# A change to a kernel

A Trainium2 kernel in raw Bass. Each change is traced through the code before it is run; then its result is given, and at the end why.

## The inputs

From the reference program:

~~~python
D_MODEL = 2048
BATCH = 1
SEQ = 256
DEPTH = 1
CHUNK = 64
Q_BLOCK = 128
MEM_LEN = 256
EPS = 1e-6
CONV_WIDTH = 1024
SHORT_CONV_K = 3
DIFF_HEADS = 8
DIFF_QK_DIM = 64
DIFF_V_DIM = 2 * DIFF_QK_DIM
DIFF_QK_WIDTH = DIFF_HEADS * 2 * DIFF_QK_DIM
DIFF_WIDTH = DIFF_HEADS * DIFF_V_DIM
CROSS_HEADS = 4
CROSS_HEAD_DIM = 256
CROSS_WIDTH = CROSS_HEADS * CROSS_HEAD_DIM
N_BRANCH = 3
D_FF = 5632
FFN_CONV_K = 3
IN_SPLITS = (CONV_WIDTH, CONV_WIDTH, CONV_WIDTH, DIFF_QK_WIDTH, DIFF_QK_WIDTH, DIFF_WIDTH, CROSS_WIDTH)
IN_WIDTH = sum(IN_SPLITS)
IN_OFFSETS = tuple(int(o) for o in np.cumsum(IN_SPLITS)[:-1])
kernel_name = "hybrid_gated_conv_diffattn_memxattn_block"
_drawn_inputs = setup_inputs
def setup_inputs(seed: int = 0) -> dict:
    key = jax.random.key(seed)
    ks = jax.random.split(key, 26)
    def nrm(k, shape, scale):
        return jax.random.normal(k, shape, jnp.float32) * scale
    def gain(k, shape):
        return 1.0 + 0.05 * jax.random.normal(k, shape, jnp.float32)
    L, D = DEPTH, D_MODEL
    return {
        "x": nrm(ks[0], (BATCH, SEQ, D), 1.0),
        "mem": nrm(ks[1], (BATCH, MEM_LEN, D), 1.0),
        "g_mix_pre": gain(ks[2], (L, D)),
        "w_in": nrm(ks[3], (L, D, IN_WIDTH), D ** -0.5),
        "w_gate": nrm(ks[4], (L, D, N_BRANCH * D), D ** -0.5),
        "b_gate": nrm(ks[5], (L, N_BRANCH * D), 0.02),
        "conv_w": nrm(ks[6], (L, SHORT_CONV_K, CONV_WIDTH), SHORT_CONV_K ** -0.5),
        "w_conv_out": nrm(ks[7], (L, CONV_WIDTH, D), CONV_WIDTH ** -0.5),
        "lambda_q1": nrm(ks[8], (L, DIFF_QK_DIM), 0.1),
        "lambda_k1": nrm(ks[9], (L, DIFF_QK_DIM), 0.1),
        "lambda_q2": nrm(ks[10], (L, DIFF_QK_DIM), 0.1),
        "lambda_k2": nrm(ks[11], (L, DIFF_QK_DIM), 0.1),
        "g_diff_sub": gain(ks[12], (L, DIFF_V_DIM)),
        "w_diff_out": nrm(ks[13], (L, DIFF_WIDTH, D), DIFF_WIDTH ** -0.5),
        "g_mem": gain(ks[14], (L, D)),
        "w_mem_kv": nrm(ks[15], (L, D, 2 * CROSS_WIDTH), D ** -0.5),
        "w_cross_out": nrm(ks[16], (L, CROSS_WIDTH, D), CROSS_WIDTH ** -0.5),
        "w_o": nrm(ks[17], (L, D, D), D ** -0.5),
        "g_mix_post": gain(ks[18], (L, D)),
        "g_ffn_pre": gain(ks[19], (L, D)),
        "w_up": nrm(ks[20], (L, D, 2 * D_FF), D ** -0.5),
        "ffn_conv_w": nrm(ks[21], (L, FFN_CONV_K, 2 * D_FF), FFN_CONV_K ** -0.5),
        "w_down": nrm(ks[22], (L, D_FF, D), D_FF ** -0.5),
        "g_ffn_post": gain(ks[23], (L, D)),
    }
def setup_inputs(seed=0):
    import zlib
    import numpy as np
    out = dict(_drawn_inputs(seed))
    spreads = {}
    factors = {'b_gate': 8.0, 'lambda_k1': 8.0, 'lambda_q2': 8.0, 'g_mem': 8.0}
    for name, (base, spread) in spreads.items():
        noise = np.random.default_rng([zlib.crc32(name.encode()), seed]).standard_normal(out[name].shape)
        drawn = base * np.exp(spread * noise) if base else spread * noise
        out[name] = __import__('jax').numpy.asarray(drawn.astype(out[name].dtype))
    for name, factor in factors.items():
        out[name] = (out[name] * factor).astype(out[name].dtype)
    return out
~~~

## The kernel

This version passes the check below. Parts that the changes do not touch are left out, as marked.

~~~python
from contextlib import ExitStack
import concourse.bass as bass
from concourse import mybir
F32 = mybir.dt.float32
F32R = mybir.dt.float32r
ALU = mybir.AluOpType
ACT = mybir.ActivationFunctionType
AX = mybir.AxisListType
P = 128
NT = 2
TOK = NT * P
CW = 512
BPC = CW // P
KB = 2
RING = 4
EPS = 1e-6
LAMBDA_INIT = 0.8 - 0.6 * 1.0
AHEAD = 1
def build_block_kernel(nc, x, mem, g_mix_pre, w_in, w_gate, b_gate, conv_w, w_conv_out,
                       lambda_q1, lambda_k1, lambda_q2, lambda_k2, g_diff_sub, w_diff_out,
                       g_mem, w_mem_kv, w_cross_out, w_o, g_mix_post,
                       g_ffn_pre, w_up, ffn_conv_w, w_down, g_ffn_post, out):
    D = x.shape[2]
    CONV = conv_w.shape[2]
    FF = w_down.shape[1]
    CROSS = w_cross_out.shape[1]
    DIFF = w_diff_out.shape[1]
    DH, DQK = 8, 64
    CH, CHD = 4, CROSS // 4
    DK = D // P
    HK = CONV // P
    FK = FF // P
    NCH = D // CW
    NUP = FF // CW
    GATE_OF = (0, 2, 1)
# ... lines 36 to 40 left out
    NP = len(proj)
    turned = [p for p in proj if p[0] in ("mk", "xq", "cv", "cb", "dq", "dk")]
    TI = {p: k for k, p in enumerate(turned)}
    X_PREP = [(1, 7), (2, 7), (3, 7), (4, 5)]
    CROSS_STEP = 7
    T_MERGE = len(turned)
    T_UP = T_MERGE + NCH
    CB = DK // KB
    OB = HK // KB
    DB = FK // KB
    DBV = -(-DB // RING) * RING
    SB = CB + OB
    N_BR = NP * CB
    N_O = N_BR + 3 * NCH * SB
    N_UP = N_O + NCH * CB
    N_DN = N_UP + 2 * NUP * CB
    E_BR = NP // 2
    E_O = E_BR + 3 * NCH
    E_UP = E_O + NCH // 2
    E_DN = E_UP + NUP
    with ExitStack() as ctx:
        def sem(name):
            return ctx.enter_context(nc.semaphore(name))
        K = 1024
        base = -(-nc.sbuf_base // 32) * 32
        CONST, CONST_SIZE = 48 * K, 3 * K + 512
        RA = CONST + CONST_SIZE
        RB = RA + 32 * K
        RD = RB + 32 * K
        RC = RD + 76 * K
        ctx.enter_context(nc.sbuf_tensor("arena", [P, (RC + 16 * K) // 4], F32))
        def at(name, offset, shape, dt=F32):
            return nc.alloc_sbuf_tensor_at(name, shape, dt, offset=base + offset)
        raw = [at(f"raw{s}", 4 * K * s, [P, KB, CW]) for s in range(RING)]
        w_hi = [at(f"w_hi{s}", 16 * K + 4 * K * s, [P, KB, CW], F32R) for s in range(RING)]
        w_lo = [at(f"w_lo{s}", 32 * K + 4 * K * s, [P, KB, CW], F32R) for s in range(RING)]
# ... lines 77 to 85 left out
        ident = const("ident", [P, P])
        NV = 2 * DK + 3 * HK + 1
        gmem_v = const("gmem_v", [P, DK])
# ... lines 89 to 95 left out
        sq_mem = const("sq_mem", [P, NT])
# ... lines 97 to 124 left out
        memT_hi = at("memT_hi", RB, [P, DK, TOK], F32R)
        memT_lo = at("memT_lo", RB + 16 * K, [P, DK, TOK], F32R)
# ... lines 127 to 132 left out
        mem_sb = at("mem_sb", RC, [P, NT, D])
# ... lines 134 to 174 left out
        down_junk = at("down_junk", RB + 104 * K, [P, CW])
        PS = ctx.enter_context(nc.psum_tensor("PS", [P, 8, CW], F32))
        ACC = [PS[:, 0:2, :], PS[:, 2:4, :]]
        TURN = PS[:, 4:6, :].rearrange("p b (c t) -> p (b c) t", t=TOK)
        SCORE = PS[:, 6:8, :]
        SCORE_T = PS[:, 6:8, :].rearrange("p b (c t) -> p (b c) t", t=TOK)
        mem_in = [sem(f"mem_in{g}") for g in range(NCH)]
        x_in = [sem(f"x_in{g}") for g in range(NCH)]
        gmem_in, vec_in, lam_in, up_rows_in = (sem(n) for n in ("gmem_in", "vec_in", "lam_in", "up_rows_in"))
        bias_in, xres_in, gpost_in, glast_in = (sem(n) for n in ("bias_in", "xres_in", "gpost_in", "glast_in"))
        raw_in = [sem(f"raw_in{s}") for s in range(RING)]
        stream_pace = sem("stream_pace")
        norm_pace = sem("norm_pace")
        hi_ready = sem("hi_ready")
        lo_ready = sem("lo_ready")
        block_done = sem("block_done")
        evacuated = [sem("evacuated0"), sem("evacuated1")]
        ident_ready, zero_ready, const_turned, const_ready = (sem(n) for n in ("ident_ready", "zero_ready", "const_turned", "const_ready"))
        prep_turned, prep_hi, prep_lo = (sem(n) for n in ("prep_turned", "prep_hi", "prep_lo"))
        squares = sem("squares")
        rms_ready = sem("rms_ready")
        rms_mean = sem("rms_mean")
        lam_mul, lam_dot, lam_e, lam_ready = (sem(n) for n in ("lam_mul", "lam_dot", "lam_e", "lam_ready"))
        turned_done = sem("turned_done")
        turned_read = sem("turned_read")
# ... lines 200 to 210 left out
        block = ctx.enter_context(nc.Block())
        def cols(w, k0, c0):
            return w[0, k0 * P:(k0 + KB) * P, bass.ds(c0, CW)].rearrange("(c p) n -> p c n", p=P)
        def down_landed(j, i):
            per_chunk = len(range(i % RING, DB, RING))
            return 4 * N_DN + 16 * (j * per_chunk + i // RING + 1)
        @block.sync
        def _(sp):
            def load(n, i, w, k0, c0):
                if not isinstance(n, int) or n + i >= RING:
                    sp.wait_ge(lo_ready, n + i - RING + 1)
                    if not isinstance(n, int):
                        sp.sem_inc(stream_pace, 1)
                sp.dma_start(raw[i % RING][:], cols(w, k0, c0)).then_inc(raw_in[i % RING], 16)
            def constants():
                for dst, src in ((vec_rows[0:DK, :], g_mix_pre[0].rearrange("(b p) -> b p", p=P)),
                                 (vec_rows[DK:2 * DK, :], g_ffn_pre[0].rearrange("(b p) -> b p", p=P)),
                                 (vec_rows[2 * DK:2 * DK + 3 * HK, :], conv_w[0].rearrange("k (b p) -> (k b) p", p=P)),
                                 (vec_rows[2 * DK + 3 * HK:NV, :], g_diff_sub)):
                    sp.dma_start(dst, src).then_inc(vec_in, 16)
                sp.dma_start(up_rows[0:2 * FK, :, :], ffn_conv_w[0].rearrange("k (b p) -> b k p", p=P)).then_inc(up_rows_in, 16)
                for n, l in enumerate((lambda_q1, lambda_k1, lambda_q2, lambda_k2)):
                    sp.dma_start(lam_rows[:, n, :], l[0].partition_broadcast(P)).then_inc(lam_in, 16)
            for c, (name, half) in enumerate(proj):
                for i in range(CB):
                    if c == 0 and i < NCH:
                        sp.dma_start(mem_sb[:, :, i * CW:(i + 1) * CW],
                                     mem[0, :, i * CW:(i + 1) * CW].rearrange("(t p) n -> p t n", p=P)).then_inc(mem_in[i], 16)
                    if name == "mk":
                        load(c * CB, i, w_mem_kv, i * KB, half * CW)
                    elif name == "mv":
                        load(c * CB, i, w_mem_kv, i * KB, CROSS + half * CW)
                    else:
                        load(c * CB, i, w_in, i * KB, in_cols[name] + half * CW)
                    if c == 0 and i == NCH - 1:
                        constants()
                    if c == 0 and i >= NCH:
                        g = i - NCH
                        sp.dma_start(x_sb[:, :, g * CW:(g + 1) * CW],
                                     x[0, :, g * CW:(g + 1) * CW].rearrange("(t p) n -> p t n", p=P)).then_inc(x_in[g], 16)
            def branch_step(r, j):
                q = NCH * r + j
                n = N_BR + SB * q
                for i in range(CB):
                    load(n, i, w_gate, i * KB, GATE_OF[r] * D + j * CW)
                    if r == 1 and isinstance(j, int) and i in (5, 7):
                        t = (5, 7).index(i)
                        sp.wait_ge(block_done, N_BR + SB * NCH)
                        sp.dma_start(x_res[:, t, :], x[0, t * P:(t + 1) * P, :]).then_inc(xres_in, 16)
                    if i == 4:
                        sp.wait_ge(evacuated[0], E_BR + q)
                        if not isinstance(q, int):
                            sp.sem_inc(stream_pace, 1)
                        sp.dma_start(bias_bc[:], b_gate[0, bass.ds(GATE_OF[r] * D + j * CW, CW)].partition_broadcast(P)).then_inc(bias_in, 16)
                for i in range(OB):
                    load(n, CB + i, (w_conv_out, w_cross_out, w_diff_out)[r], i * KB, j * CW)
            for r in range(3):
                branch_step(r, 0)
                if r == 2:
                    sp.wait_ge(block_done, N_BR + SB * 2 * NCH)
                    sp.dma_start(g_post[:], g_mix_post[0, :].partition_broadcast(P)).then_inc(gpost_in, 16)
                with sp.Fori(1, NCH) as j:
                    branch_step(r, j)
# ... lines 274 to 281 left out
            def down_chunk(j):
                for i in range(DB):
                    load(N_DN + DBV * j, i, w_down, i * KB, j * CW)
                    if i == 6 and isinstance(j, int):
                        sp.wait_ge(block_done, N_DN)
                        sp.dma_start(g_last[:], g_ffn_post[0, :].partition_broadcast(P)).then_inc(glast_in, 16)
# ... lines 288 to 304 left out
            def rms(dst, sums, width):
                nc.gpsimd.tensor_scalar(mean_sq[:], sums, 1.0 / width, EPS, ALU.mult, ALU.add).then_inc(rms_mean, 1)
                rms_count[0] += 1
                pool.wait_ge(rms_mean, rms_count[0])
                nc.gpsimd.tensor_tensor(dst, mean_sq[:], minus_half[:], ALU.pow).then_inc(rms_ready, 1)
                pool.wait_ge(rms_ready, rms_count[0])
# ... lines 311 to 337 left out
        def _(act):
# ... lines 339 to 341 left out
            nc.scalar.activation(table_warm[:], minus_half[:], ACT.Exp)
            def split(n, i, landed=None, inc=1):
                act.wait_ge(raw_in[i % RING], 4 * n + 16 * (i // RING + 1) if landed is None else landed)
                if not isinstance(n, int) or n + i >= RING:
                    act.wait_ge(block_done, n + i - RING + 1)
                nc.scalar.activation(w_hi[i % RING][:], raw[i % RING][:], ACT.Copy).then_inc(hi_ready, inc)
            def prepare(G, g, src, gains, dst):
                act.wait_ge(prep_turned, G + 1)
                for b in range(BPC):
                    last = nc.scalar.activation(dst[:, BPC * g + b, :], src[:, b, :], ACT.Copy,
                                                scale=gains[:, BPC * g + b:BPC * g + b + 1])
                    if b % KB == KB - 1:
                        last.then_inc(prep_hi, 1)
            def row_squares(n, src, dst, t):
                if n:
                    act.wait_ge(squares, n)
                nc.scalar.activation(junk_wide[:], src[:, t, :], ACT.Square, accum_out=dst[:, t:t + 1]).then_inc(squares, 1)
            def evacuate(c, n_end, dst, scale):
                act.wait_ge(block_done, n_end)
                for t in range(NT):
                    last = nc.scalar.activation(dst[:, t, :], ACC[c % 2][:, t, :], ACT.Copy, scale=scale[:, t:t + 1])
                last.then_inc(evacuated[c % 2], 1)
            def after_projection(c):
                name, half = proj[c]
                s = slice(half * CW, (half + 1) * CW)
                n_end = (c + 1) * CB
                if c == 0:
                    act.wait_ge(rms_ready, 1)
                if c == 4:
                    act.wait_ge(rms_ready, 2)
                if name == "mv":
                    evacuate(c, n_end, mv_tok[:, :, s], r_mem)
                elif name == "dv":
                    evacuate(c, n_end, v_tok[:, :, s], r_x)
                elif name == "cc":
                    if half:
                        act.wait_ge(evacuated[(c - 1) % 2], (c - 1) // 2 + 1)
                    evacuate(c, n_end, cc_sb, r_x)
                elif name != "cv":
                    if TI[proj[c]]:
                        act.wait_ge(turned_done, TI[proj[c]])
                    evacuate(c, n_end, stage, r_mem if name == "mk" else r_x)
            def first_tap(k, dst, taps):
                act.wait_ge(turned_done, k + 1)
                for b in range(BPC):
                    last = nc.scalar.activation(dst[:, b, :], TURN[:, b, :], ACT.Copy, scale=taps[b])
                last.then_inc(tap0, 1)
            def cross_exp(h):
                act.wait_ge(x_top, h + 1)
                for t in range(NT):
                    last = nc.scalar.activation(p_cross[:, t, :], PS[:, 6, t * TOK:(t + 1) * TOK], ACT.Exp,
                                                bias=neg_top[:, 0, t:t + 1], scale=CHD ** -0.5,
                                                accum_out=psum_e[:, 0, t:t + 1])
                last.then_inc(x_exp, 1)
            act.wait_ge(const_ready, 1)
            prepare(0, 0, TURN, gmem_v, memT_hi)
            for c, (name, half) in enumerate(proj):
                for i in range(CB):
                    split(c * CB, i)
                    if i == 3 and c:
                        after_projection(c - 1)
                    if c == 0 and i in (1, 3, 5):
                        g = (i + 1) // 2
                        prepare(g, g, (TURN, SCORE_T)[g % 2], gmem_v, memT_hi)
                    if c == 0 and i >= 6:
                        row_squares(i - 6, mem_sb, sq_mem, i - 6)
                    if (c, i) in X_PREP:
                        g = X_PREP.index((c, i))
                        if g == 0:
                            act.wait_ge(const_ready, 3)
                        prepare(NCH + g, g, SCORE_T, g_pre_v, hT_hi)
                    if c == 1 and i in (4, 5):
                        if i == 4:
                            for g in range(NCH):
                                act.wait_ge(x_in[g], 16)
                        row_squares(i - 2, x_sb, sq_x, i - 4)
                    if c == 1 and i == 6:
                        act.wait_ge(lam_dot, 1)
# ... lines 420 to 424 left out
                    if i == 6 and c and proj[c - 1][0] == "cb":
                        hp = proj[c - 1][1]
                        act.wait_ge(turned_read, TI[proj[c - 1]] + 1)
                        nc.scalar.activation(y_conv_hi[:, BPC * hp:BPC * (hp + 1), :], y_tmp[:], ACT.Copy).then_inc(yconv_hi, 1)
                    h = c - CROSS_STEP
                    if 0 <= h < CH:
                        if i == 4:
                            cross_exp(h)
                        if i == 7:
                            act.wait_ge(x_pT, h + 1)
                            nc.scalar.activation(p_crossT[:], PS[:, 7, :].rearrange("p (a b) -> p a b", a=NT), ACT.Copy).then_inc(x_pT_sb, 1)
                        if i == 7:
                            act.wait_ge(x_oT, h + 1)
                            nc.scalar.activation(y_cross_hi[:, 2 * h:2 * h + 2, :],
                                                 PS[:, 6, :].rearrange("p (a b) -> p a b", a=2), ACT.Copy).then_inc(x_hi, 1)
            def merge_hi(j):
                act.wait_ge(turned_done, T_MERGE + j + 1)
                nc.scalar.activation(mixT_hi[:, bass.ds(BPC * j, BPC), :], TURN, ACT.Copy, scale=0.5).then_inc(mix_hi, 1)
            def branch_step(r, j, jp):
                q = NCH * r + j
                n = N_BR + SB * q
                for i in range(SB):
                    split(n, i)
                    if i == 3 and isinstance(q, int) and q == 0:
                        after_projection(NP - 1)
                    if i == 5 and r == 2 and jp is not None:
                        merge_hi(jp)
                    if r < 2:
                        if i == 4:
                            act.wait_ge(d_top, q + 1)
                            for t, (s0, s1) in enumerate(((0, P), (P, 3 * P))):
                                for m in range(2):
                                    last = nc.scalar.activation(p_diff[:, m, s0:s1], SCORE[:, m, s0:s1], ACT.Exp,
                                                                bias=neg_top[:, t, m:m + 1], scale=DQK ** -0.5,
                                                                accum_out=psum_e[:, t, m:m + 1])
                            last.then_inc(d_exp, 1)
                        if i == 7:
                            act.wait_ge(d_aT, q + 1)
                            nc.scalar.activation(a_diffT[:], PS[:, 4, 0:3 * P], ACT.Copy).then_inc(d_aT_sb, 1)
                        if i == 8:
                            act.wait_ge(d_o, q + 1)
                            for t in range(NT):
                                last = nc.scalar.activation(o_diff[:, t, :], PS[:, 5, t * P:(t + 1) * P], ACT.Square,
                                                            accum_out=sq_o[:, t:t + 1])
                            last.then_inc(d_sq, 1)
                        if i == 11:
                            act.wait_ge(d_oT, q + 1)
                            nc.scalar.activation(y_diff_hi[:, bass.ds(q, 1), :], PS[:, 4, 0:TOK].rearrange("p (a t) -> p a t", a=1), ACT.Copy,
                                                 scale=g_sub[:, 0:1]).then_inc(d_hi, 1)
                    if i == 11:
                        act.wait_ge(evacuated[0], E_BR + q + 1)
                        act.wait_ge(evacuated[1], E_BR + q)
                        nc.scalar.activation(gate_tanh[:], gate_pre[:], ACT.Tanh, scale=0.5).then_inc(gate_ready, 1)
# ... lines 478 to 495 left out
            def up_evacuate(k, n_end, parity):
                act.wait_ge(turned_done, k)
                act.wait_ge(block_done, n_end)
                for t in range(NT):
                    last = nc.scalar.activation(up_stage[:, t, :], ACC[parity][:, t, :], ACT.Copy, scale=r_h2[:, t:t + 1])
                last.then_inc(evacuated[parity], 1)
            def up_first_tap(k, dst, blk):
                act.wait_ge(turned_done, k + 1)
                for b in range(BPC):
                    last = nc.scalar.activation(dst[:, b, :], TURN[:, b, :], ACT.Copy, scale=up_taps[:, 2, bass.ds(blk + b, 1)])
                last.then_inc(tap0, 1)
# ... lines 507 to 546 left out
            def down_squares(jp):
                act.wait_ge(block_done, N_DN + DBV * (jp + 1))
                for t in range(NT):
                    act.wait_ge(down_sq, AHEAD + NT * jp + t)
                    nc.scalar.activation(down_junk[:], PS[:, bass.ds(NT * jp + t, 1), :].rearrange("p a n -> p (a n)"), ACT.Square,
                                         accum_out=sq_part2[:, t, bass.ds(jp, 1)]).then_inc(down_sq, 1)
# ... lines 553 to 563 left out
        @block.vector
        def _(dve):
            def split(n, i, inc=1):
                dve.wait_ge(hi_ready, n + i + 1)
                nc.vector.tensor_tensor(w_lo[i % RING][:], raw[i % RING][:], w_hi[i % RING][:].bitcast(F32),
                                        ALU.subtract).then_inc(lo_ready, inc)
            def prepare(G, g, src, gains, hi, lo):
                for b in range(BPC):
                    kb = BPC * g + b
                    if b % KB == 0:
                        dve.wait_ge(prep_hi, 2 * G + b // KB + 1)
                    last = nc.vector.scalar_tensor_tensor(out=lo[:, kb, :], in0=src[:, b, :], scalar=gains[:, kb:kb + 1],
                                                          in1=hi[:, kb, :].bitcast(F32), op0=ALU.mult, op1=ALU.subtract)
                    if b % KB == KB - 1:
                        last.then_inc(prep_lo, 1)
            dve.sem_inc(prod_done, AHEAD)
            dve.sem_inc(act_lo_done, AHEAD)
            dve.wait_ge(const_turned, 1)
            nc.vector.tensor_copy(gmem_v[:], PS[:, 0, 0:DK]).then_inc(const_ready, 1)
            dve.wait_ge(const_ready, 1)
            prepare(0, 0, TURN, gmem_v, memT_hi, memT_lo)
            def constants():
                dve.wait_ge(const_turned, 2)
                nc.vector.tensor_copy(vecs[:], PS[:, 2, 0:NV]).then_inc(const_ready, 1)
                nc.vector.tensor_copy(up_taps[:], PS[:, 3, 0:6 * FK].rearrange("p (k b) -> p k b", k=3)).then_inc(const_ready, 1)
                dve.wait_ge(const_ready, 3)
                nc.vector.tensor_scalar(g_sub[:], vecs[:, NV - 1:NV], 1.0 - LAMBDA_INIT, None, ALU.mult).then_inc(const_ready, 1)
                dve.wait_ge(lam_in, 64)
                nc.vector.tensor_tensor(lam_prod[:], lam_rows[:, 0:4:2, :], lam_rows[:, 1:4:2, :], ALU.mult).then_inc(lam_mul, 1)
                dve.wait_ge(lam_mul, 1)
                nc.vector.tensor_reduce(lam_dots[:], lam_prod[:], AX.X, ALU.add).then_inc(lam_dot, 1)
# ... lines 595 to 605 left out
            def conv_count(k):
                if isinstance(k, int) and k < T_UP:
                    return [TI[("cv", 0)], TI[("cv", 1)]].index(k)
                return k - T_UP + 2
            def after_projection(c, i):
                name, half = proj[c]
                k = TI.get(proj[c])
                s = slice(half * BPC, (half + 1) * BPC)
                if i == 3 and name == "cv":
                    dve.wait_ge(turned_done, k)
                    dve.wait_ge(evacuated[(c - 1) % 2], (c - 1) // 2 + 1)
                    dve.wait_ge(block_done, (c + 1) * CB)
                    for t in range(NT):
                        last = nc.vector.scalar_tensor_tensor(out=stage[:, t, :], in0=ACC[c % 2][:, t, :], scalar=r_x[:, t:t + 1],
                                                              in1=cc_sb[:, t, :], op0=ALU.mult, op1=ALU.mult)
                    last.then_inc(evacuated[c % 2], 1)
                if i == 5 and name == "cv":
                    turned_conv(k, convT[:, s, :], lambda m, b: taps_v[:, m * HK + half * BPC + b:m * HK + half * BPC + b + 1])
                if i == 5 and name in ("mk", "xq", "dq", "dk"):
                    dve.wait_ge(turned_done, k + 1)
                    dst = {"mk": mkT, "xq": xqT, "dq": qT, "dk": kT}[name]
                    nc.vector.tensor_copy(dst[:, s, :], TURN).then_inc(turned_read, 1)
                if i == 5 and name == "cb":
                    dve.wait_ge(turned_done, k + 1)
                    if half == 0:
                        dve.wait_ge(turned_read, TI[("cv", 1)] + 1)
                    else:
                        dve.wait_ge(yconv_lo, 1)
                    nc.vector.tensor_tensor(y_tmp[:], TURN, convT[:, s, :], ALU.mult).then_inc(turned_read, 1)
                if i == 6 and name == "cb":
                    dve.wait_ge(yconv_hi, half + 1)
                    nc.vector.tensor_tensor(y_conv_lo[:, s, :], y_tmp[:], y_conv_hi[:, s, :].bitcast(F32),
                                            ALU.subtract).then_inc(yconv_lo, 1)
            for c, (name, half) in enumerate(proj):
                for i in range(CB):
                    split(c * CB, i)
                    if c:
                        after_projection(c - 1, i)
                    if c == 0 and i in (1, 3, 5):
                        g = (i + 1) // 2
                        prepare(g, g, (TURN, SCORE_T)[g % 2], gmem_v, memT_hi, memT_lo)
                    if c == 1 and i == 0:
                        constants()
                    if (c, i) in X_PREP:
                        g = X_PREP.index((c, i))
                        prepare(NCH + g, g, SCORE_T, g_pre_v, hT_hi, hT_lo)
                    if c == 2 and i == 0:
                        dve.wait_ge(lam_e, 1)
                        nc.vector.scalar_tensor_tensor(out=minus_lam[:], in0=lam_exp[:, 1:2], scalar=LAMBDA_INIT, in1=lam_exp[:, 0:1],
                                                       op0=ALU.subtract, op1=ALU.subtract).then_inc(lam_ready, 1)
                    h = c - CROSS_STEP
                    if 0 <= h < CH:
                        if i == 3:
# ... lines 659 to 663 left out
                            dve.wait_ge(x_max, h + 1)
                            nc.vector.tensor_scalar(neg_top[:, 0, :], top[:, 0, :], -CHD ** -0.5, None, ALU.mult).then_inc(x_top, 1)
                        if i == 5:
                            dve.wait_ge(x_exp, h + 1)
# ... lines 668 to 698 left out
            def branch_step(r, j, rp, jp):
                q = NCH * r + j
                n = N_BR + SB * q
                for i in range(SB):
                    split(n, i)
                    if i == 3 and rp is not None:
                        gate_product(rp, jp, q - 1)
                    if i == 5 and rp == 2:
                        merge_lo(jp)
                    if r < 2:
                        if i == 3:
                            dve.wait_ge(d_scores, q + 1)
                            nc.vector.memset(SCORE[0:64, :, 64:128], -1e37)
                            nc.vector.memset(SCORE[0:64, :, 320:384], -1e37).then_inc(d_mask, 1)
                            dve.wait_ge(d_mask, q + 1)
                            nc.vector.tensor_reduce(top[:, 0, :], SCORE[:, :, 0:P], AX.X, ALU.max)
                            nc.vector.tensor_reduce(top[:, 1, :], SCORE[:, :, P:3 * P], AX.X, ALU.max).then_inc(d_max, 1)
                            dve.wait_ge(d_max, q + 1)
                            nc.vector.tensor_scalar(neg_top[:], top[:], -DQK ** -0.5, None, ALU.mult).then_inc(d_top, 1)
                        if i == 5:
                            dve.wait_ge(d_exp, q + 1)
                            nc.vector.reciprocal(inv_e[:], psum_e[:]).then_inc(d_inv, 1)
                            dve.wait_ge(d_inv, 2 * q + 1)
                            nc.vector.tensor_scalar(lam_inv[:], inv_e[:, :, 1], minus_lam[:, 0:1], None, ALU.mult).then_inc(d_inv, 1)
                            dve.wait_ge(d_inv, 2 * q + 2)
                            for t, (s0, s1) in enumerate(((0, P), (P, 3 * P))):
                                last = nc.vector.tensor_scalar(p_diff[:, 1, s0:s1], p_diff[:, 1, s0:s1], lam_inv[:, t:t + 1], None, ALU.mult)
                            last.then_inc(d_scaled, 1)
                            dve.wait_ge(d_scaled, q + 1)
                            for t, (s0, s1) in enumerate(((0, P), (P, 3 * P))):
                                last = nc.vector.scalar_tensor_tensor(out=a_diff[:, s0:s1], in0=p_diff[:, 0, s0:s1], scalar=inv_e[:, t, 0:1],
                                                                      in1=p_diff[:, 1, s0:s1], op0=ALU.mult, op1=ALU.add)
                            last.then_inc(d_a, 1)
                        if i == 9:
                            dve.wait_ge(d_r, q + 1)
                            for t in range(NT):
                                last = nc.vector.tensor_scalar(o_diff[:, t, :], PS[:, 5, t * P:(t + 1) * P], r_o[:, t:t + 1], None, ALU.mult)
                            last.then_inc(d_on, 1)
                    if i == 11:
                        dve.wait_ge(block_done, n + CB)
                        dve.wait_ge(bias_in, 16 * (q + 1))
                        if rp is not None:
                            dve.wait_ge(gate_ready, q)
                        for t in range(NT):
                            last = nc.vector.scalar_tensor_tensor(out=gate_pre[:, t, :], in0=ACC[0][:, t, :], scalar=r_x[:, t:t + 1],
                                                                  in1=bias_bc[:], op0=ALU.mult, op1=ALU.add)
                        last.then_inc(evacuated[0], 1)
                    if r < 2 and i == 11:
                        dve.wait_ge(d_hi, q + 1)
                        nc.vector.scalar_tensor_tensor(out=y_diff_lo[:, bass.ds(q, 1), :].rearrange("p a t -> p (a t)"), in0=PS[:, 4, 0:TOK],
                                                       scalar=g_sub[:, 0:1],
                                                       in1=y_diff_hi[:, bass.ds(q, 1), :].bitcast(F32).rearrange("p a t -> p (a t)"),
                                                       op0=ALU.mult, op1=ALU.subtract).then_inc(d_lo, 1)
# ... lines 752 to 844 left out
            for g in range(NCH):
                s = slice(g * CW, (g + 1) * CW)
                for t in range(NT):
                    nc.vector.scalar_tensor_tensor(out=y_down[:, t, s], in0=y_down[:, t, s], scalar=r_out[:, t:t + 1],
                                                   in1=x_res[:, t, s], op0=ALU.mult, op1=ALU.add).then_inc(out_ready, 1)
        @block.tensor
        def _(pe):
            def multiply(n, i, nblk, hi, lo, acc, inc=1):
                pe.wait_ge(lo_ready, n + i + 1)
                for c in range(KB):
                    k = KB * i + c
                    first, last_k = k == 0, k == KB * nblk - 1
                    for t in range(NT):
                        s = slice(t * P, (t + 1) * P)
                        o = acc(t)
                        a_hi, a_lo, b_hi, b_lo = hi[:, k, s], lo[:, k, s], w_hi[i % RING][:, c, :], w_lo[i % RING][:, c, :]
                        nc.tensor.matmul(o, a_hi, b_hi, start=first, stop=False)
                        nc.tensor.matmul(o, a_hi, b_lo, start=False, stop=False)
                        last = nc.tensor.matmul(o, a_lo, b_hi, start=False, stop=last_k)
                last.then_inc(block_done, inc)
            def turn(src, dst, signal):
                for t in range(NT):
                    for b in range(BPC):
                        last = nc.tensor.transpose(dst[:, b, t * P:(t + 1) * P], src[:, t, b * P:(b + 1) * P], ident[:])
                last.then_inc(signal, 1)
            pe.wait_ge(ident_ready, 1)
            pe.wait_ge(gmem_in, 16)
            nc.tensor.transpose(PS[:, 0, 0:DK], gmem_rows[0:DK, :], ident[0:DK, 0:DK]).then_inc(const_turned, 1)
            def turn_memory(g):
                if g >= 2:
                    pe.wait_ge(prep_lo, 2 * (g - 1))
                pe.wait_ge(mem_in[g], 16)
                turn(mem_sb[:, :, g * CW:(g + 1) * CW], (TURN, SCORE_T)[g % 2], prep_turned)
            def turn_constants():
                pe.wait_ge(vec_in, 64)
                pe.wait_ge(up_rows_in, 16)
                nc.tensor.transpose(PS[:, 2, 0:NV], vec_rows[0:NV, :], ident[0:NV, 0:NV])
                for k in range(3):
                    last = nc.tensor.transpose(PS[:, 3, k * 2 * FK:(k + 1) * 2 * FK], up_rows[0:2 * FK, k, :], ident[0:2 * FK, 0:2 * FK])
                last.then_inc(const_turned, 1)
            turn_memory(0)
            turn_memory(1)
            pe.wait_ge(const_ready, 1)
            for c, (name, half) in enumerate(proj):
                acc = ACC[c % 2]
                if c >= 2:
                    pe.wait_ge(evacuated[c % 2], c // 2)
                elif c == 1:
                    pe.wait_ge(const_ready, 3)
                on_mem = name in ("mk", "mv")
                for i in range(CB):
                    if c == 0 or c == NCH:
                        pe.wait_ge(prep_lo, (0 if c == 0 else 2 * NCH) + i + 1)
                    multiply(c * CB, i, CB, memT_hi if on_mem else hT_hi, memT_lo if on_mem else hT_lo, lambda t: acc[:, t, :])
                    if i == 1 and c and proj[c - 1] in TI:
                        k = TI[proj[c - 1]]
                        pe.wait_ge(evacuated[(c - 1) % 2], (c - 1) // 2 + 1)
                        if k:
                            pe.wait_ge(turned_read, k)
                        turn(stage, TURN, turned_done)
                    if c == 0 and i in (0, 2):
                        turn_memory(2 + i // 2)
                    if c == 0 and i == CB - 1:
                        turn_constants()
                    if (c, i + 4) in X_PREP:
                        g = X_PREP.index((c, i + 4))
                        pe.wait_ge(x_in[g], 16)
                        pe.wait_ge(prep_lo, 2 * (NCH + g))
                        turn(x_sb[:, :, g * CW:(g + 1) * CW], SCORE_T, prep_turned)
                    h = c - CROSS_STEP
# ... lines 915 to 939 left out
            def turn_merged(k):
                pe.wait_ge(gated_sum, k - T_MERGE + NCH + 1)
                pe.wait_ge(turned_read, k)
                turn(stage, TURN, turned_done)
            def branch_step(r, j, jp):
                q = NCH * r + j
                n = N_BR + SB * q
                pe.wait_ge(evacuated[0], E_BR + q)
                for i in range(SB):
                    if i < CB:
                        multiply(n, i, CB, hT_hi, hT_lo, lambda t: ACC[0][:, t, :])
                    else:
                        if i == CB:
                            pe.wait_ge(evacuated[1], E_BR + q)
                            pe.wait_ge(*((yconv_lo, 2), (x_lo, CH), (d_lo, DH))[r])
                        y_hi, y_lo = ((y_conv_hi, y_conv_lo), (y_cross_hi, y_cross_lo), (y_diff_hi, y_diff_lo))[r]
                        multiply_out(n, i, y_hi, y_lo)
                    if i == 1 and r == 2 and jp is not None:
                        turn_merged(T_MERGE + jp)
                    if r < 2:
                        if i == 0:
                            pe.wait_ge(d_qk, q + 1)
                            for m in range(2):
                                s = slice(m * DQK, (m + 1) * DQK)
                                nc.tensor.matmul(PS[:, 6 + m, 0:P], qk_head[s, 0, 0:P], qk_head[s, 1, 0:P], start=True, stop=True)
                                last = nc.tensor.matmul(PS[:, 6 + m, P:3 * P], qk_head[s, 0, P:2 * P], qk_head[s, 1, :], start=True, stop=True)
                            last.then_inc(d_scores, 1)
                        if i == 3:
                            pe.wait_ge(d_a, q + 1)
                            for b in range(3):
                                last = nc.tensor.transpose(PS[:, 4, b * P:(b + 1) * P], a_diff[:, b * P:(b + 1) * P], ident[:])
                            last.then_inc(d_aT, 1)
                        if i == 4:
                            pe.wait_ge(d_aT_sb, q + 1)
                            if isinstance(q, int) and q == 0:
                                pe.wait_ge(evacuated[1], E_BR)
                            v0, v1 = (v_tok[:, kb, bass.ds(q * P, P)] for kb in range(2))
                            nc.tensor.matmul(PS[:, 5, 0:P], a_diffT[:, 0:P], v0, start=True, stop=True)
                            nc.tensor.matmul(PS[:, 5, P:2 * P], a_diffT[:, P:2 * P], v0, start=True, stop=False)
                            nc.tensor.matmul(PS[:, 5, P:2 * P], a_diffT[:, 2 * P:3 * P], v1, start=False, stop=True).then_inc(d_o, 1)
                        if i == 7:
                            pe.wait_ge(d_on, q + 1)
                            for t in range(NT):
                                last = nc.tensor.transpose(PS[:, 4, t * P:(t + 1) * P], o_diff[:, t, :], ident[:])
                            last.then_inc(d_oT, 1)
# ... lines 985 to 1008 left out
            def up_turn(k, parity, count):
                pe.wait_ge(evacuated[parity], count)
                pe.wait_ge(turned_read, k)
                turn(up_stage, TURN, turned_done)
# ... lines 1013 to 1048 left out
_INS = ['x', 'mem', 'g_mix_pre', 'w_in', 'w_gate', 'b_gate', 'conv_w', 'w_conv_out', 'lambda_q1', 'lambda_k1',
        'lambda_q2', 'lambda_k2', 'g_diff_sub', 'w_diff_out', 'g_mem', 'w_mem_kv', 'w_cross_out', 'w_o',
        'g_mix_post', 'g_ffn_pre', 'w_up', 'ffn_conv_w', 'w_down', 'g_ffn_post']
def kernel(**inputs):
# ... lines 1053 to 1058 left out
    for name in _INS:
        a = _np.ascontiguousarray(inputs[name])
        arrays[f"in_{name}_dram"] = a
        args.append(nc.dram_tensor(f"in_{name}_dram", a.shape, _mybir.dt.from_np(a.dtype), kind="ExternalInput").ap())
    out = nc.dram_tensor("out_0_dram", inputs["x"].shape, _mybir.dt.float32, kind="ExternalOutput").ap()
# ... lines 1064 to 1067 left out
~~~

## The check

Each version is built for the chip and then run in the instruction-level simulator with its race detector on. The run must end, and the outputs must be finite and agree with the reference within bounds. A version can fail by a data race, a semaphore race, a deadlock, NaN or inf, wrong values, a read of memory that it has not written, or a refusal by the build. The simulator fills memory that was never written with NaN and refuses most reads of bytes that still belong to an earlier tile.

## Change 1, to the kernel above

~~~diff
--- before.py
+++ after.py
@@ -16,6 +16,7 @@
 EPS = 1e-6
 LAMBDA_INIT = 0.8 - 0.6 * 1.0
 AHEAD = 1
+WARM = 8
 def build_block_kernel(nc, x, mem, g_mix_pre, w_in, w_gate, b_gate, conv_w, w_conv_out,
                        lambda_q1, lambda_k1, lambda_q2, lambda_k2, g_diff_sub, w_diff_out,
                        g_mem, w_mem_kv, w_cross_out, w_o, g_mix_post,
@@ -178,7 +179,11 @@
         TURN = PS[:, 4:6, :].rearrange("p b (c t) -> p (b c) t", t=TOK)
         SCORE = PS[:, 6:8, :]
         SCORE_T = PS[:, 6:8, :].rearrange("p b (c t) -> p (b c) t", t=TOK)
-        mem_in = [sem(f"mem_in{g}") for g in range(NCH)]
+        def mem_t(k):
+            bank = 4 + NCH - 1 if k == 1 else 4 + k // KB % NCH
+            return PS[:, bank, k % KB * TOK:(k % KB + 1) * TOK]
+        mem_in = [sem(f"mem_in{p}") for p in range(CB)]
+        first_raw = sem("first_raw")
         x_in = [sem(f"x_in{g}") for g in range(NCH)]
         gmem_in, vec_in, lam_in, up_rows_in = (sem(n) for n in ("gmem_in", "vec_in", "lam_in", "up_rows_in"))
         bias_in, xres_in, gpost_in, glast_in = (sem(n) for n in ("bias_in", "xres_in", "gpost_in", "glast_in"))
@@ -190,6 +195,9 @@
         block_done = sem("block_done")
         evacuated = [sem("evacuated0"), sem("evacuated1")]
         ident_ready, zero_ready, const_turned, const_ready = (sem(n) for n in ("ident_ready", "zero_ready", "const_turned", "const_ready"))
+        mem_turned = sem("mem_turned")
+        first_hi = sem("first_hi")
+        first_lo = sem("first_lo")
         prep_turned, prep_hi, prep_lo = (sem(n) for n in ("prep_turned", "prep_hi", "prep_lo"))
         squares = sem("squares")
         rms_ready = sem("rms_ready")
@@ -222,6 +230,13 @@
                     if not isinstance(n, int):
                         sp.sem_inc(stream_pace, 1)
                 sp.dma_start(raw[i % RING][:], cols(w, k0, c0)).then_inc(raw_in[i % RING], 16)
+            def mem_piece(p):
+                cs = slice(p * KB * P, (p + 1) * KB * P)
+                sp.dma_start(mem_sb[:, :, cs], mem[0, :, cs].rearrange("(t p) n -> p t n", p=P)).then_inc(mem_in[p], 16)
+            def first_block():
+                w = cols(w_mem_kv, 0, CROSS)
+                sp.dma_start(raw[0][:, 0, :], w[:, 0, :]).then_inc(first_raw, 16)
+                sp.dma_start(raw[0][:, 1:KB, :], w[:, 1:KB, :]).then_inc(raw_in[0], 16)
             def constants():
                 for dst, src in ((vec_rows[0:DK, :], g_mix_pre[0].rearrange("(b p) -> b p", p=P)),
                                  (vec_rows[DK:2 * DK, :], g_ffn_pre[0].rearrange("(b p) -> b p", p=P)),
@@ -233,10 +248,11 @@
                     sp.dma_start(lam_rows[:, n, :], l[0].partition_broadcast(P)).then_inc(lam_in, 16)
             for c, (name, half) in enumerate(proj):
                 for i in range(CB):
-                    if c == 0 and i < NCH:
-                        sp.dma_start(mem_sb[:, :, i * CW:(i + 1) * CW],
-                                     mem[0, :, i * CW:(i + 1) * CW].rearrange("(t p) n -> p t n", p=P)).then_inc(mem_in[i], 16)
-                    if name == "mk":
+                    if c == 0:
+                        mem_piece(i)
+                    if c == 0 and i == 0:
+                        first_block()
+                    elif name == "mk":
                         load(c * CB, i, w_mem_kv, i * KB, half * CW)
                     elif name == "mv":
                         load(c * CB, i, w_mem_kv, i * KB, CROSS + half * CW)
@@ -244,8 +260,8 @@
                         load(c * CB, i, w_in, i * KB, in_cols[name] + half * CW)
                     if c == 0 and i == NCH - 1:
                         constants()
-                    if c == 0 and i >= NCH:
-                        g = i - NCH
+                    if c == 1 and i < NCH:
+                        g = i
                         sp.dma_start(x_sb[:, :, g * CW:(g + 1) * CW],
                                      x[0, :, g * CW:(g + 1) * CW].rearrange("(t p) n -> p t n", p=P)).then_inc(x_in[g], 16)
             def branch_step(r, j):
@@ -345,8 +361,22 @@
                 if not isinstance(n, int) or n + i >= RING:
                     act.wait_ge(block_done, n + i - RING + 1)
                 nc.scalar.activation(w_hi[i % RING][:], raw[i % RING][:], ACT.Copy).then_inc(hi_ready, inc)
+            def memory_tile(k):
+                return nc.scalar.activation(memT_hi[:, k, :], mem_t(k), ACT.Copy, scale=gmem_v[:, k:k + 1])
+            def prepare_memory(p):
+                act.wait_ge(mem_turned, p + 1)
+                memory_tile(KB * p)
+                memory_tile(KB * p + 1).then_inc(prep_hi, 1)
+            def first_block():
+                act.wait_ge(mem_turned, 1)
+                memory_tile(0).then_inc(first_hi, 1)
+                act.wait_ge(first_raw, 16)
+                nc.scalar.activation(w_hi[0][:, 0, :], raw[0][:, 0, :], ACT.Copy).then_inc(first_hi, 1)
+                memory_tile(1).then_inc(prep_hi, 1)
+                act.wait_ge(raw_in[0], 16)
+                nc.scalar.activation(w_hi[0][:, 1, :], raw[0][:, 1, :], ACT.Copy).then_inc(hi_ready, 1)
             def prepare(G, g, src, gains, dst):
-                act.wait_ge(prep_turned, G + 1)
+                act.wait_ge(prep_turned, G - NCH + 1)
                 for b in range(BPC):
                     last = nc.scalar.activation(dst[:, BPC * g + b, :], src[:, b, :], ACT.Copy,
                                                 scale=gains[:, BPC * g + b:BPC * g + b + 1])
@@ -394,23 +424,23 @@
                                                 accum_out=psum_e[:, 0, t:t + 1])
                 last.then_inc(x_exp, 1)
             act.wait_ge(const_ready, 1)
-            prepare(0, 0, TURN, gmem_v, memT_hi)
+            first_block()
             for c, (name, half) in enumerate(proj):
                 for i in range(CB):
-                    split(c * CB, i)
+                    if c or i:
+                        split(c * CB, i)
+                    if c == 0 and i + 1 < CB:
+                        prepare_memory(i + 1)
                     if i == 3 and c:
                         after_projection(c - 1)
-                    if c == 0 and i in (1, 3, 5):
-                        g = (i + 1) // 2
-                        prepare(g, g, (TURN, SCORE_T)[g % 2], gmem_v, memT_hi)
-                    if c == 0 and i >= 6:
-                        row_squares(i - 6, mem_sb, sq_mem, i - 6)
+                    if c == 1 and i < NT:
+                        row_squares(i, mem_sb, sq_mem, i)
                     if (c, i) in X_PREP:
                         g = X_PREP.index((c, i))
                         if g == 0:
                             act.wait_ge(const_ready, 3)
                         prepare(NCH + g, g, SCORE_T, g_pre_v, hT_hi)
-                    if c == 1 and i in (4, 5):
+                    if c == 2 and i in (4, 5):
                         if i == 4:
                             for g in range(NCH):
                                 act.wait_ge(x_in[g], 16)
@@ -567,6 +597,22 @@
                 dve.wait_ge(hi_ready, n + i + 1)
                 nc.vector.tensor_tensor(w_lo[i % RING][:], raw[i % RING][:], w_hi[i % RING][:].bitcast(F32),
                                         ALU.subtract).then_inc(lo_ready, inc)
+            def memory_tile(k):
+                return nc.vector.scalar_tensor_tensor(out=memT_lo[:, k, :], in0=mem_t(k), scalar=gmem_v[:, k:k + 1],
+                                                      in1=memT_hi[:, k, :].bitcast(F32), op0=ALU.mult, op1=ALU.subtract)
+            def prepare_memory(p):
+                dve.wait_ge(prep_hi, p + 1)
+                memory_tile(KB * p)
+                memory_tile(KB * p + 1).then_inc(prep_lo, 1)
+            def first_block():
+                dve.wait_ge(first_hi, 1)
+                memory_tile(0).then_inc(first_lo, 1)
+                dve.wait_ge(first_hi, 2)
+                nc.vector.tensor_tensor(w_lo[0][:, 0, :], raw[0][:, 0, :], w_hi[0][:, 0, :].bitcast(F32), ALU.subtract).then_inc(first_lo, 1)
+                dve.wait_ge(prep_hi, 1)
+                memory_tile(1).then_inc(prep_lo, 1)
+                dve.wait_ge(hi_ready, 1)
+                nc.vector.tensor_tensor(w_lo[0][:, 1, :], raw[0][:, 1, :], w_hi[0][:, 1, :].bitcast(F32), ALU.subtract).then_inc(lo_ready, 1)
             def prepare(G, g, src, gains, hi, lo):
                 for b in range(BPC):
                     kb = BPC * g + b
@@ -581,7 +627,7 @@
             dve.wait_ge(const_turned, 1)
             nc.vector.tensor_copy(gmem_v[:], PS[:, 0, 0:DK]).then_inc(const_ready, 1)
             dve.wait_ge(const_ready, 1)
-            prepare(0, 0, TURN, gmem_v, memT_hi, memT_lo)
+            first_block()
             def constants():
                 dve.wait_ge(const_turned, 2)
                 nc.vector.tensor_copy(vecs[:], PS[:, 2, 0:NV]).then_inc(const_ready, 1)
@@ -638,12 +684,12 @@
                                             ALU.subtract).then_inc(yconv_lo, 1)
             for c, (name, half) in enumerate(proj):
                 for i in range(CB):
-                    split(c * CB, i)
+                    if c or i:
+                        split(c * CB, i)
                     if c:
                         after_projection(c - 1, i)
-                    if c == 0 and i in (1, 3, 5):
-                        g = (i + 1) // 2
-                        prepare(g, g, (TURN, SCORE_T)[g % 2], gmem_v, memT_hi, memT_lo)
+                    if c == 0 and i + 1 < CB:
+                        prepare_memory(i + 1)
                     if c == 1 and i == 0:
                         constants()
                     if (c, i) in X_PREP:
@@ -862,19 +908,43 @@
                         nc.tensor.matmul(o, a_hi, b_lo, start=False, stop=False)
                         last = nc.tensor.matmul(o, a_lo, b_hi, start=False, stop=last_k)
                 last.then_inc(block_done, inc)
+            def warm(count):
+                for _ in range(count):
+                    nc.tensor.matmul(PS[:, 3, 0:P], ident[:], ident[:], start=True, stop=True)
             def turn(src, dst, signal):
                 for t in range(NT):
                     for b in range(BPC):
                         last = nc.tensor.transpose(dst[:, b, t * P:(t + 1) * P], src[:, t, b * P:(b + 1) * P], ident[:])
                 last.then_inc(signal, 1)
             pe.wait_ge(ident_ready, 1)
+            warm(WARM)
             pe.wait_ge(gmem_in, 16)
             nc.tensor.transpose(PS[:, 0, 0:DK], gmem_rows[0:DK, :], ident[0:DK, 0:DK]).then_inc(const_turned, 1)
-            def turn_memory(g):
-                if g >= 2:
-                    pe.wait_ge(prep_lo, 2 * (g - 1))
-                pe.wait_ge(mem_in[g], 16)
-                turn(mem_sb[:, :, g * CW:(g + 1) * CW], (TURN, SCORE_T)[g % 2], prep_turned)
+            def turn_memory(p):
+                if p >= 4:
+                    pe.wait_ge(prep_lo, p - 3)
+                pe.wait_ge(mem_in[p], 16)
+                for t in range(NT):
+                    for k in range(KB):
+                        c0 = (KB * p + k) * P
+                        last = nc.tensor.transpose(mem_t(KB * p + k)[:, t * P:(t + 1) * P], mem_sb[:, t, c0:c0 + P], ident[:])
+                last.then_inc(mem_turned, 1)
+            def first_block():
+                for c in range(KB):
+                    if c == 0:
+                        pe.wait_ge(first_lo, 2)
+                    else:
+                        pe.wait_ge(prep_lo, 1)
+                        pe.wait_ge(lo_ready, 1)
+                    for t in range(NT):
+                        s = slice(t * P, (t + 1) * P)
+                        o = ACC[0][:, t, :]
+                        nc.tensor.matmul(o, memT_hi[:, c, s], w_hi[0][:, c, :], start=c == 0, stop=False)
+                        nc.tensor.matmul(o, memT_hi[:, c, s], w_lo[0][:, c, :], start=False, stop=False)
+                        last = nc.tensor.matmul(o, memT_lo[:, c, s], w_hi[0][:, c, :], start=False, stop=False)
+                    if c == 0:
+                        turn_memory(1)
+                last.then_inc(block_done, 1)
             def turn_constants():
                 pe.wait_ge(vec_in, 64)
                 pe.wait_ge(up_rows_in, 16)
@@ -883,7 +953,7 @@
                     last = nc.tensor.transpose(PS[:, 3, k * 2 * FK:(k + 1) * 2 * FK], up_rows[0:2 * FK, k, :], ident[0:2 * FK, 0:2 * FK])
                 last.then_inc(const_turned, 1)
             turn_memory(0)
-            turn_memory(1)
+            warm(WARM)
             pe.wait_ge(const_ready, 1)
             for c, (name, half) in enumerate(proj):
                 acc = ACC[c % 2]
@@ -893,6 +963,11 @@
                     pe.wait_ge(const_ready, 3)
                 on_mem = name in ("mk", "mv")
                 for i in range(CB):
+                    if c == 0 and 0 < i < CB - 1:
+                        turn_memory(i + 1)
+                    if c == 0 and i == 0:
+                        first_block()
+                        continue
                     if c == 0 or c == NCH:
                         pe.wait_ge(prep_lo, (0 if c == 0 else 2 * NCH) + i + 1)
                     multiply(c * CB, i, CB, memT_hi if on_mem else hT_hi, memT_lo if on_mem else hT_lo, lambda t: acc[:, t, :])
@@ -902,8 +977,6 @@
                         if k:
                             pe.wait_ge(turned_read, k)
                         turn(stage, TURN, turned_done)
-                    if c == 0 and i in (0, 2):
-                        turn_memory(2 + i // 2)
                     if c == 0 and i == CB - 1:
                         turn_constants()
                     if (c, i + 4) in X_PREP:
~~~

### Trace

1. The diff in order.
   - `WARM = 8`.
   - `mem_t(k)`: PSUM map for memory tiles, banks 4 to 7. `mem_in` grows from 4 to 8. New semaphores are `first_raw`, `mem_turned`, `first_hi` and `first_lo`.
   - SP: 8 `mem_piece` DMAs. Block 0 comes as two DMAs into `raw[0]`. The `x` DMAs move from c=0, i=4..7 to c=1, i=0..3.
   - ACT: `first_block`, `prepare_memory`, `prep_turned` target `G - NCH + 1`. Memory squares move to c=1, i=0,1, and x squares to c=2, i=4,5.
   - DVE: matching `first_block` and `prepare_memory`.
   - PE: `warm` into bank 3, per-piece `turn_memory`, `first_block`, and turns placed before each multiply.

2. Sizes: DK=16, KB=2, CB=8, NCH=4, TOK=256, RING=4. `mem_t` gives k=0: bank 4, columns 0-255; k=1: bank 7, columns 256-511; k=2,3: bank 5; 4,5: bank 6; 6,7: bank 7; 8,9: bank 4; 10,11: bank 5; 12,13: bank 6; 14,15: bank 7. Each tile is [128,256] fp32, 1 KiB, so it stays in one bank. k=1 and k=7 share the same bytes.

3. Is k=1 overwritten by k=7 too early? Piece 3 is turned at PE i=2. Before that, `first_block` ran `pe.wait_ge(prep_lo, 1)`, and DVE raises that count on `memory_tile(1)`, itself after `prep_hi` 1 from ACT's read. Both reads of k=1 are finished before piece 3.

4. Reuse of the other banks: `if p >= 4: pe.wait_ge(prep_lo, p - 3)`. p=4 waits for 1, so piece 0 is consumed; its tile 0 is also covered by `first_lo` 2. p=5 waits for 2, p=6 for 3, p=7 for 4, each the piece that held that bank. ACT's reads precede DVE's through `prep_hi`.

5. Do ACT and DVE read one bank together? The Trainium skill's PSUM page makes even read against read in one bank and quadrant a collision. In the first block DVE reads bank 4 for tile 0 (after `first_hi` 1) while ACT may read bank 7 for tile 1. DVE reads tile 1 only after `prep_hi` 1. For later p, DVE starts after both ACT reads, and ACT's next piece sits in the next bank. ACT reaches piece 3 (bank 7) only after `mem_turned` 4, which follows `prep_lo` 1. PE turning piece 1 writes bank 5, which nobody reads then. The odd bank for k=1 is exactly what separates the engines.

6. `warm` writes `PS[:, 3, 0:P]` from fp32 `ident`, after `ident_ready`. 128 columns fit a bank, and both operands are fp32 in SBUF. Bank 3's first reader is DVE's `up_taps` copy behind `const_turned` 2. `turn_constants` overwrites it later on the same PE, whose matmuls land in program order. The gmem transpose is in bank 0, untouched by either warm run. Block 0's ACC matmuls into bank 0 come after `const_ready` 1, so the gmem copy is done.

7. First block operands. PE at c=0 waits `first_lo` 2. Increment 1 is `memT_lo` tile 0; increment 2 is `w_lo[0][:,0]`, issued after `first_hi` 2, so `memT_hi` tile 0 and `w_hi[0][:,0]` exist. At c=1, `prep_lo` 1 covers both `memT` tiles 1, and `lo_ready` 1 covers `w_hi`/`w_lo[0][:,1]`. Raw halves: ACT waits `first_raw` 16, then `raw_in[0]` 16. The DMAs write disjoint halves under different semaphores.

8. Accumulation: the first matmul per t has `start=c == 0`, each t in its own bank. At c=1 start is false, although the first matmul flag for c=0 is used only on the hi-hi product. The transposes in between touch bank 5 only. i=1 starts at k=2, so no restart; stop comes at k=15. The products are the same hi-hi, hi-lo, lo-hi.

9. Counters. `hi_ready`, `lo_ready`, `block_done` each get one from block 0, and `split(0,0)` is skipped on both engines. `raw_in[0]` gets 16 for block 0; block 4 wants 32. Its DMA waits `lo_ready` 1, after ACT met 16 and both raw halves were read. At c=1, i=0: 4*8+16=48, matched. `prep_hi` and `prep_lo` end memory at 8 = 2*NCH, so x group G=4 wants `prep_hi` 9 and 10, and its PE turn waits `prep_lo` 8. `prep_turned` now starts at zero for x: G=4 wants 1.

10. Deadlock? PE turns piece 0, then piece 1 inside block 0, then pieces 2..7 at i=1..6; i=7 adds none. ACT after block i wants piece i+1 turned. At i=1 it needs `mem_turned` 3, issued by PE before multiply(1), whose `prep_lo` 2 came at ACT/DVE i=0. Middle, i=4: `split` wants `block_done` 1; piece 5 is turned before multiply(4) and wants `prep_lo` 2. Last, i=6: piece 7 wants `prep_lo` 4; PE at i=7 wants `prep_lo` 8, produced by DVE at i=6. No cycle. SP's load 4 waits only `lo_ready` 1, and all early pieces precede it as needed; piece 7 is issued before load 7.

11. Moved x loads: (1,3) on PE waits `x_in[0]`, whose DMA is issued after load 8, which needs only `lo_ready` 5. ACT squares at c=2, i=4 wait all four. Counts n=2,3 still follow n=0,1. `rms_ready` 1 is wanted at c=1, i=3, after memory squares at i=0,1; `rms_ready` 2 at c=5, after c=2. `mem_sb` has landed then, since ACT passed `mem_turned` 8.

12. Does a later tenant of `mem_sb` or `junk_wide` meet the later squares? The addresses of `junk_wide`, `x_sb`, `hT_hi` and `hT_lo` are in omitted lines. x_sb itself is read by PE until (4,1), so it outlives the squares. DVE's first `hT_lo` write at (1,7) is behind ACT's `prep_hi`, after the memory squares. For `junk_wide` at c=2 the aliasing cannot be settled from the printed lines; no conflict is shown.

13. TURN at (1,1) and SCORE_T at (1,3) reuse banks 4-7. PE already waited `prep_lo` 8 at c=0, i=7, so all memory reads are over.

14. Weight columns: SP's first block reads `cols(w_mem_kv, 0, CROSS)`, right exactly when `proj[0]` is `("mv", 0)`. `proj` is in lines 36 to 40, left out. The generic branch for mv at half 0 gives the same CROSS; with mk first, values would be wrong. Nothing printed contradicts mv first.

15. Weighing: no failure follows from the printed lines. The riskiest new access is `mem_t(1)` in bank 7, shared with k=7 and closed by `pe.wait_ge(prep_lo, 1)` in PE's `first_block`. Remaining doubts are `proj[0]` and the place of `junk_wide`. The forecast is a pass.

Verdict before the run: it passes the check (chance of passing: 82 in 100).

### Result

The version passed the check. It also gave the right result on a Trainium2 chip.

## Why change 1 passed

A near version failed with a data race:

~~~text
PsumBankConflict: PSUM bank conflict (core 0): DVE READ(PS) and the earlier Activation READ(PS) both use PSUM bank 4, partitions 0-31, and nothing orders them: the earlier instruction is Activation instruction #5 and engine DVE is only synchronized with Activation instructions through #3.
Prior Instruction I-1469 : ACT Activation out=[dt.float32r@memT_hi_96_set+256:[[4096, 128], [1, 256]]] in=[dt.float32@PS_set+2304:[[4096, 128], [1, 256]], 0, dt.float32@gmem_v_62_set+1:[[16, 128], [1, 1]], 0] func=ActivationFunctionType.Copy  update:S[prep_hi]++1
[cut]
~~~

From that version to this one:

~~~diff
--- before.py
+++ after.py
@@ -180,5 +180,7 @@
         SCORE = PS[:, 6:8, :]
         SCORE_T = PS[:, 6:8, :].rearrange("p b (c t) -> p (b c) t", t=TOK)
-        MEM_T = [PS[:, 4 + b, :].rearrange("p (c t) -> p c t", t=TOK) for b in range(4)]
+        def mem_t(k):
+            bank = 4 + NCH - 1 if k == 1 else 4 + k // KB % NCH
+            return PS[:, bank, k % KB * TOK:(k % KB + 1) * TOK]
         mem_in = [sem(f"mem_in{p}") for p in range(CB)]
         first_raw = sem("first_raw")
@@ -361,5 +363,5 @@
                 nc.scalar.activation(w_hi[i % RING][:], raw[i % RING][:], ACT.Copy).then_inc(hi_ready, inc)
             def memory_tile(k):
-                return nc.scalar.activation(memT_hi[:, k, :], MEM_T[k // KB % 4][:, k % KB, :], ACT.Copy, scale=gmem_v[:, k:k + 1])
+                return nc.scalar.activation(memT_hi[:, k, :], mem_t(k), ACT.Copy, scale=gmem_v[:, k:k + 1])
             def prepare_memory(p):
                 act.wait_ge(mem_turned, p + 1)
@@ -597,5 +599,5 @@
                                         ALU.subtract).then_inc(lo_ready, inc)
             def memory_tile(k):
-                return nc.vector.scalar_tensor_tensor(out=memT_lo[:, k, :], in0=MEM_T[k // KB % 4][:, k % KB, :], scalar=gmem_v[:, k:k + 1],
+                return nc.vector.scalar_tensor_tensor(out=memT_lo[:, k, :], in0=mem_t(k), scalar=gmem_v[:, k:k + 1],
                                                       in1=memT_hi[:, k, :].bitcast(F32), op0=ALU.mult, op1=ALU.subtract)
             def prepare_memory(p):
@@ -926,5 +928,5 @@
                     for k in range(KB):
                         c0 = (KB * p + k) * P
-                        last = nc.tensor.transpose(MEM_T[p % 4][:, k, t * P:(t + 1) * P], mem_sb[:, t, c0:c0 + P], ident[:])
+                        last = nc.tensor.transpose(mem_t(KB * p + k)[:, t * P:(t + 1) * P], mem_sb[:, t, c0:c0 + P], ident[:])
                 last.then_inc(mem_turned, 1)
             def first_block():
~~~

The riskiest place is the first block. ACT signals `memory_tile(0).then_inc(first_hi, 1)`, then issues the `w_hi[0][:, 0, :]` copy and `memory_tile(1).then_inc(prep_hi, 1)`. DVE starts its read of tile 0 after `dve.wait_ge(first_hi, 1)`, so nothing orders it against ACT's read of tile 1.

In the near version both tiles lay in bank 4. The message names ACT's read at `PS_set+2304`, which is 4*512+256: bank 4, second half, with `update:S[prep_hi]++1`, so it is `memory_tile(1)`. DVE was synchronized only through Activation #3, likely `memory_tile(0)`, two instructions before #5. The DVE read is not printed in full; it is likely tile 0.

This version keeps the same waits and moves only tile 1: `bank = 4 + NCH - 1 if k == 1` gives bank 7. Its later tenant k=7 arrives with piece 3, after `pe.wait_ge(prep_lo, 1)` in PE's `first_block`.

The deciding rule, from the message and the PSUM page of the Trainium skill, is that two engines may not be in one bank and quadrant at once, even when both only read. The given result reports a correct chip run of this version; no chip run of the near version is shown.

The trace in hindsight. The forecast was right. Step 5 decided it: it set DVE's read of tile 0 in bank 4 beside ACT's read of tile 1 and named the separate bank as what keeps them apart, which is the pair the near version's message points to. Step 3 closed the cost of that move, the bytes shared by k=1 and k=7.

Step 13 has one false detail, which changes nothing. Step 14 and the pass put `("mv", 0)` first, and `turned` leaves out "mv". So `proj[c - 1] in TI` is false at c=1, and PE writes no TURN at (1,1). SCORE_T at (1,3) is real, and the wait for `prep_lo` 8 covers it and every later TURN. The other steps hold. Recounted: `raw_in[0]` targets 16, 32 and 48, `prep_lo` 8 before the x groups, and `mem_turned` 3 at ACT i=1 all hold.

Steps 12 and 14 rested on left-out lines. The pass shows that loading block 0 from column `CROSS` gives right values, and that the checker found no conflict over `junk_wide`; its address stays unprinted.

To carry over. When a combined signal between ACT and DVE is split into finer ones over PSUM tiles, check by bank and quadrant, reads against reads included, which tile one engine may read while the other reads its neighbour. If a tile is moved to another bank for this, check that the bank's next writer waits for both readers.
